# A change to a kernel

A Trainium2 kernel in raw Bass. Each change is traced through the code before it is run; then its result is given, and at the end why.

## The inputs

From the reference program:

~~~python
D_MODEL = 1024
BATCH = 1
SEQ = 512
DEPTH = 1
HEAD_DIM = 64
FOX_HEADS = 8
SB_HEADS = 4
POOL_GROUPS = 4
POOL_WINDOWS = (2, 4, 8, 16)
POOL_GROUP_DIM = 64
FOX_W = FOX_HEADS * HEAD_DIM
SB_W = SB_HEADS * HEAD_DIM
POOL_W = POOL_GROUPS * POOL_GROUP_DIM
D_MIX = FOX_W + POOL_W + SB_W
Q_BLOCK = 128
EPS = 1e-6
NEG = -1e30
IN_SPLITS = (
    FOX_W, FOX_W, FOX_W, FOX_W,
    FOX_HEADS,
    POOL_W, POOL_W,
    SB_W, SB_W, SB_W, SB_W,
)
D_IN = sum(IN_SPLITS)
DEPTH_2 = 2
N_A_LAYERS = DEPTH_2 // 2
N_B_LAYERS = DEPTH_2 - N_A_LAYERS
M_HEADS = 4
M_DV = D_MODEL // M_HEADS
M_DK = M_DV // 2
M_CHUNK = 64
GATE_CAP = 15.0
M_QK_W = M_HEADS * M_DK
M_V_W = M_HEADS * M_DV
M_IN_COLS = 2 * M_QK_W + 2 * M_V_W + 2 * M_HEADS
M_SPLITS = [M_QK_W, 2 * M_QK_W, 2 * M_QK_W + M_V_W, 2 * M_QK_W + 2 * M_V_W, 2 * M_QK_W + 2 * M_V_W + M_HEADS]
A_HEAD_DIM = 64
A_Q_HEADS = D_MODEL // A_HEAD_DIM
A_KV_HEADS = 4
A_GROUP = A_Q_HEADS // A_KV_HEADS
WINDOW = 128
PLE_DIM = 256
def setup_inputs(seed=0):
    out = dict(first_inputs(seed))
    for name, value in second_inputs(seed + 1).items():
        if name != "x":
            out[name + "_2"] = value
    return out
def setup_inputs(seed=0):
    import zlib
    import numpy as np
    out = dict(_drawn_inputs(seed))
    spreads = {}
    factors = {'norm_g': 4.388,
     'q_norm_g': 31.036,
     'k_norm_g': 26.308,
     'pool_scale': 22.882,
     'a_b_igate_2': 200.0,
     'a_head_norm_g_2': 200.0,
     'kv_b_2': 8.0,
     'b_b_q_2': 47.857,
     'b_sinks_2': 8.0,
     'b_b_o_2': 4.247,
     'ple_b_gate_2': 8.0,
     'a_b_fgate_2': 8.0}
    for name, (base, spread) in spreads.items():
        noise = np.random.default_rng([zlib.crc32(name.encode()), seed]).standard_normal(out[name].shape)
        drawn = base * np.exp(spread * noise) if base else spread * noise
        out[name] = __import__('jax').numpy.asarray(drawn.astype(out[name].dtype))
    for name, factor in factors.items():
        out[name] = (out[name] * factor).astype(out[name].dtype)
    return out
~~~

## The kernel

This version passes the check below. Parts that the changes do not touch are left out, as marked.

~~~python
from contextlib import ExitStack
import numpy as np
import concourse.bass as bass
from concourse import mybir
F32 = mybir.dt.float32
F32R = mybir.dt.float32r
I32 = mybir.dt.int32
BF16 = mybir.dt.bfloat16
ACT = mybir.ActivationFunctionType
ALU = mybir.AluOpType
P = 128
T = 512
NT = T // P
D = 1024
KD = D // P
D_FF = 4 * D
HALF_FF = D_FF // 2 // P
HD = 64
FOX_HEADS, SB_HEADS, POOL_GROUPS = 8, 4, 4
M_HEADS, M_DK, M_DV = 4, 128, 256
Q_HEADS = 16
POOL_WINDOWS = (2, 4, 8, 16)
PAD = POOL_WINDOWS[-1]
ROPE_DIM, ROPE_THETA = 16, 500000.0
ROPE_APART = 32
ALPHA = float((2 * 2) ** 0.25)
EPS, LN_EPS, CAP = 1e-6, 1e-5, 15.0
QK_SCALE = HD ** -0.5
NEG = -1e30
RAW_SLOTS, W_SLOTS = 2, 4
X_PARTS = 4
# ... lines 32 to 47 stand in the diff
PHASES += [(n.format(1), t, b, e) for n, t, b, e in _MLP]
class Phase:
    def __init__(self, first, tiles, per_tile, act_before, dve_before, reader):
        self.first, self.tiles, self.per_tile, self.reader = first, tiles, per_tile, reader
        self.blocks = int(tiles * per_tile)
        self.last = first + self.blocks
        self.act_before, self.dve_before = act_before, dve_before
        self.before = act_before if reader == "act" else dve_before
        self.bank_read = {}
def plan():
    out, block, act, dve, held = {}, 0, 0, 0, {}
    for name, tiles, per_tile, reader in PHASES:
        ph = out[name] = Phase(block, tiles, per_tile, act, dve, reader)
        ph.bank_read = dict(held)
        banks = VALUE_BANKS.get(name, [i % ACC for i in range(tiles)])
# ... lines 63 to 68 left out
PLAN, N_BLOCKS = plan()
def constant_columns():
# ... lines 71 to 81 left out
    count = np.minimum(np.arange(PAD)[None, None, :] + 1.0, window[:, :, None])
# ... lines 83 to 95 left out
    at, cols = {}, []
    for name, a in parts.items():
        a = np.asarray(a, np.float32)
        at[name] = (sum(x.shape[1] for x in cols), a.shape[1])
        cols.append(a)
    return at, np.ascontiguousarray(np.concatenate(cols, 1))
CONST_AT, CONSTANTS = constant_columns()
# ... lines 103 to 112 left out
def grouped(eng, n, step, group=4):
    full = n // group
# ... lines 115 to 128 left out
def build(nc, x, weights, constants, params, positions, ple_in, out):
    with ExitStack() as ctx:
        def sb(name, shape, dt=F32, where=None):
            if where is None:
                return ctx.enter_context(nc.sbuf_tensor(name, shape, dt, side="right"))
            return where.enter_context(nc.sbuf_tensor(name, shape, dt, side="left"))
        def sem(name):
            return ctx.enter_context(nc.semaphore(name))
        X = sb("X", [P, KD, T])
        A_hi = sb("A_hi", [P, KD, T], F32R, ctx)
        A_lo = sb("A_lo", [P, KD, T], F32R, ctx)
        W_raw = sb("W_raw", [P, RAW_SLOTS, KD * P])
        W_hi = sb("W_hi", [P, W_SLOTS, KD * P], F32R, ctx)
        W_lo = sb("W_lo", [P, W_SLOTS, KD * P], F32R, ctx)
        CONST = sb("CONST", [P, CONSTANTS.shape[1]])
        PARAM = sb("PARAM", [P, N_PARAMS])
# ... lines 145 to 149 left out
        SMALL = sb("SMALL", [P, 64])
# ... lines 151 to 158 left out
        with ExitStack() as part:
# ... lines 160 to 170 left out
            with ExitStack() as sub:
# ... lines 172 to 175 left out
                PR, PT = sb("PR", [P, 2, T], F32, sub), sb("PT", [P, 4, T], F32, sub)
# ... lines 177 to 186 left out
        with ExitStack() as part:
            MQK = sb("MQK", [P, 8, T], F32, part)
            V2 = sb("V2", [P, NT, M_HEADS, M_DV + 1], F32, part)
            with ExitStack() as sub:
                X1_hi, X1_lo = sb("X1_hi", [P, T], F32R, sub), sb("X1_lo", [P, T], F32R, sub)
            O2 = sb("O2", [P, 8, T], F32, part)
            MCOL = sb("MCOL", [P, NT, 2, M_HEADS], F32, part)
            DEC = sb("DEC", [P, M_HEADS, PACKED], F32, part)
            STATS = sb("STATS", [P, M_HEADS, NT, 6], F32, part)
# ... lines 196 to 201 stand in the diff
                SELECT_B = sb("SELECT_B", [68, M_HEADS * P], BF16, sub)
        with ExitStack() as part:
            QK3 = sb("QK3", [P, 10, T], F32, part)
            V3 = sb("V3", [P, NT, 2, P], F32, part)
            RAWQ = sb("RAWQ", [P, 2, T], F32, part)
# ... lines 207 to 220 left out
        PS = ctx.enter_context(nc.psum_tensor("PS", [P, 8, T], F32))
        def const(name, width=None, row=slice(None), skip=0):
            at, full = CONST_AT[name]
            return CONST[row, at + skip:at + skip + (width or full)]
        def param(name, i=0, rows=slice(None)):
            at = PARAM_AT[name][0]
            return PARAM[rows, at + i:at + i + 1]
# ... lines 228 to 232 left out
        w_hi, w_lo = sem("w_hi"), sem("w_lo")
        raw_hi, raw_lo = sem("raw_hi"), sem("raw_lo")
        block_done = sem("block_done")
        sums_read = {"act": sem("sums_read_act"), "dve": sem("sums_read_dve")}
        by_act, by_dve = sums_read["act"], sums_read["dve"]
        a_hi, a_lo = sem("a_hi"), sem("a_lo")
# ... lines 239 to 241 left out
        stats_done, mean_ready = sem("stats_done"), sem("mean_ready")
        var_ready, sd_ready = sem("var_ready"), sem("sd_ready")
        rstd_cols, rstd_ready = sem("rstd_cols"), sem("rstd_ready")
        mean_cols, mean_held, tokens_summed = sem("mean_cols"), sem("mean_held"), sem("tokens_summed")
# ... lines 246 to 252 stand in the diff
        ones_set = sem("ones_set")
        rows_zeroed = sem("rows_zeroed")
        mix_ready = sem("mix_ready")
        gated = sem("gated")
# ... lines 257 to 259 left out
        qk_sq, qk_lo, qk_ms, qk_sd, qk_normed = (sem("qk_" + n) for n in ("sq", "lo", "ms", "sd", "normed"))
        sb_att_later = sem("sb_att_later")
        head_mean_in, minus_in = sem("head_mean_in"), sem("minus_in")
        fox_soft, fox_rows, fox_gates_in = sem("fox_soft"), sem("fox_rows"), sem("fox_gates_in")
# ... lines 264 to 269 stand in the diff
            sem("m_" + n) for n in ("spread", "dec", "scored", "w", "weighed", "var", "sd", "normed", "turned"))
        m_scaled = sem("m_scaled")
        late_gates = sem("late_gates")
        x1_hi, x1_lo = sem("x1_hi"), sem("x1_lo")
        half_gated, half_embedded = sem("half_gated"), sem("half_embedded")
        HALVES, HALF_BANKS = (slice(0, 2 * P), slice(2 * P, T)), (3, 5)
# ... lines 276 to 322 left out
        def packed_scores(h, j=None, skip=0):
            banks = PS[:, 3:6, :] if h % 2 == 0 else PS[:, 0:3, :]
# ... lines 325 to 328 left out
        def packed(buffer, slot, j=None, skip=0, width=None):
# ... lines 330 to 365 left out
        A_STAGE = {n: i for i, n in enumerate(["norm", "mixed1", "x1", "mixed2", "ln0", "ln1", "ple0", "mixed3",
# ... lines 367 to 415 left out
        def _(pe):
            def product(phase, hi, lo, ready, ready_at, beside=None, woven=False,
                        between=None, by_halves=False, apart=False, order=range(KD)):
                ph = PLAN[phase]
                per = max(1, int(ph.per_tile))
                def bank_free(i):
                    if i in ph.bank_read:
                        reader, count = ph.bank_read[i]
                        pe.wait_ge(sums_read[reader], count)
                def low_products(k):
# ... lines 426 to 430 left out
                    for i in range(WOVEN):
                        slot = (ph.first + i) % W_SLOTS
                        done = pe.matmul(PS[:, i, :], W_hi[:, slot, k * P:k * P + P], moving, start=False,
# ... lines 434 to 436 left out
                def weave():
# ... lines 438 to 457 left out
                    if apart:
                        pe.wait_ge(a_lo, ready_at + KD)
                def tile_by_halves(j):
                    slot = (ph.first + j) % W_SLOTS
                    pe.wait_ge(sums_read[ph.reader], ph.before + j - ACC + 1)
                    pe.wait_ge(w_lo, ph.first + j + 1)
                    for half, bank in zip(HALVES, HALF_BANKS):
                        for k in range(KD):
# ... lines 466 to 468 left out
                            done = pe.matmul(PS[:, bank, half], W_hi[:, slot, w], lo[:, k, half], start=False,
                                             stop=k == KD - 1)
                        done.then_inc(half_gated if half is HALVES[0] else block_done, 1)
                def tile(i, j):
# ... lines 473 to 484 left out
                    else:
                        pe.wait_ge(sums_read[ph.reader], ph.before + i - ACC + 1)
                    for b in range(per):
                        slot = (ph.first + j * per + b) % W_SLOTS
                        pe.wait_ge(w_lo, i * per + (ph.first + b + 1))
                        for count, k in enumerate(order):
# ... lines 491 to 495 left out
                            first, last = at == 0, at == per * KD - 1
                            pe.matmul(PS[:, bank, :], W_hi[:, slot, w], hi[:, kk, :], start=first, stop=False)
                            pe.matmul(PS[:, bank, :], W_lo[:, slot, w], hi[:, kk, :], start=False, stop=False)
                            done = pe.matmul(PS[:, bank, :], W_hi[:, slot, w], lo[:, kk, :], start=False, stop=last)
                        done.then_inc(block_done, 1)
                    if beside and not early(i, 1):
                        beside(i - 1)
                grouped(pe, ph.tiles, tile, ACC)
                if beside:
# ... lines 505 to 511 stand in the diff
                    w = slice(k % 2 * T, k % 2 * T + T)
                    if k == 0 and banks[t] in ph.bank_read:
                        reader, count = ph.bank_read[banks[t]]
                        pe.wait_ge(sums_read[reader], count)
                    out = PS[:, banks[t], :]
                    pe.matmul(out, A_hi[:, k, tokens], W_hi[:, slot, w], start=k == 0, stop=False)
                    pe.matmul(out, A_hi[:, k, tokens], W_lo[:, slot, w], start=False, stop=False)
                    return pe.matmul(out, A_lo[:, k, tokens], W_hi[:, slot, w], start=False, stop=k == KD - 1)
                for b in range(ph.tiles - 1):
                    pe.wait_ge(w_lo, ph.first + b + 1)
                    for k in (2 * b, 2 * b + 1):
# ... lines 523 to 534 stand in the diff
                    slot, tokens = (ph.first + b) % W_SLOTS, slice(t * P, t * P + P)
                    w = slice(k % 4 * 2 * P, (k % 4 + 1) * 2 * P)
                    out = PS[:, banks[t // 2], t % 2 * 2 * P:(t % 2 + 1) * 2 * P]
                    first, last = k == 0 and t % 2 == 0, k == KD - 1
                    pe.matmul(out, B_hi[:, k, tokens], W_hi[:, slot, w], start=first, stop=False, skip_group_check=True)
                    pe.matmul(out, B_hi[:, k, tokens], W_lo[:, slot, w], start=False, stop=False, skip_group_check=True)
                    return pe.matmul(out, B_lo[:, k, tokens], W_hi[:, slot, w], start=False, stop=last,
                                     skip_group_check=True)
                pe.wait_ge(w_lo, ph.first + 1)
                for t in range(NT):
                    for k in range(4):
                        done = multiply(0, t, k)
                done.then_inc(block_done, 1)
                between()
                pe.wait_ge(w_lo, ph.first + 2)
                for t in range(NT):
                    for k in range(4, KD):
                        done = multiply(1, t, k)
                    if t == 1:
                        done.then_inc(v3_summed, 1)
                done.then_inc(block_done, 1)
# ... lines 556 to 572 left out
            def raw_product():
# ... lines 574 to 577 left out
                def low_weights(k):
                    if k == 0:
                        pe.wait_ge(w_lo, 1)
# ... lines 581 to 608 left out
                for i in range(1, ph.tiles):
# ... lines 610 to 613 left out
                    for k in range(KD):
# ... lines 615 to 618 left out
                        done = pe.matmul(PS[:, bank, :], W_lo[:, slot, w], R_hi[:, k, :], start=False, stop=k == KD - 1)
# ... lines 620 to 774 left out
            def late_tile(i, bank, tiles=range(KD)):
# ... lines 776 to 778 left out
                for k in tiles:
# ... lines 780 to 782 left out
                    done = pe.matmul(PS[:, bank, :], W_hi[:, slot, w], A_lo[:, k, :], start=False, stop=k == KD - 1)
# ... lines 784 to 790 left out
            def stick_breaking():
                def scores(c):
# ... lines 793 to 801 left out
                    for j in range(NT):
                        for h in (2 * c, 2 * c + 1):
                            mm = pe.matmul(packed_scores(h, j)[:, 0:P], IDENT_B[:], BEFORE_B[:], start=False, stop=True,
                                           skip_group_check=True)
                    mm.then_inc(sb_scored, 1)
                def sums(h):
                    def add(part, j):
                        moving = packed(part, h % 2, j)
                        mm = pe.matmul(packed_scores(h, j), MINUS_R[:, 0, :], moving, start=False, stop=True,
                                       skip_group_check=True)
# ... lines 812 to 844 left out
                pe.wait_ge(by_act, late + 4)
# ... lines 846 to 852 left out
                sums(2)
                sums(3)
                pe.wait_ge(by_act, late + 6)
                pool_product(1)
                weigh(1)
            def memory_columns():
                pe.wait_ge(m_rows, 1)
                for t in range(NT):
                    for r in range(2):
                        mm = pe.transpose(PS[:, 6, (t * 2 + r) * M_HEADS:(t * 2 + r + 1) * M_HEADS],
                                          ROWS[:, r * 3, t * P:t * P + P], const("ident", M_HEADS, slice(0, M_HEADS)))
                mm.then_inc(m_cols_turned, 1)
            def spread_maxima(h):
                if h == 0:
                    pe.wait_ge(m_rows, 2)
                if h == 1:
                    pe.wait_ge(m_cols, 1)
                if h >= 2:
                    pe.wait_ge(m_dec, h - 1)
                plain = spread_bank(h)
                for bank in (plain, plain + 1):
                    pe.matmul(PS[:, bank, :], SELECT_B[:, h * P:h * P + P], PARTS_B[:], start=True, stop=True)
                for t in range(NT):
                    mm = pe.matmul(PS[:, plain + 1, t * P:t * P + P], IDENT_B[:], PAST_B[:], start=False,
                                   stop=True, skip_group_check=True)
                mm.then_inc(m_spread, 1)
            def matrix_memory():
                def scores(h):
                    if h >= 2:
                        pe.wait_ge(m_w, h)
                    for j in (1, 3, 2, 0):
                        if h == 0 and j == 0:
                            pe.wait_ge(by_act, PLAN["out2"].act_before)
# ... lines 886 to 900 left out
                for h in range(M_HEADS):
                    if h + 1 < M_HEADS:
                        scores(h + 1)
                    else:
                        pe.wait_ge(m_w, M_HEADS)
# ... lines 906 to 936 left out
            def from_a(phase, stage, beside=None, woven=False, between=None, by_halves=False, apart=False, order=range(KD)):
                product(phase, A_hi, A_lo, a_lo, KD * A_STAGE[stage], beside=beside, woven=woven,
                        between=between, by_halves=by_halves, apart=apart, order=order)
            def from_embedded(phase, beside=None, woven=False):
                product(phase, B_hi, B_lo, a_lo, KD * A_STAGE["ple0"], beside=beside, woven=woven)
            def project(l, half, i, k):
                ph = PLAN[f"proj{l}" + half]
                slot, bank = ph.first % W_SLOTS, PROJECTION_BANKS[i]
                if k == 0:
                    if i == 0:
                        pe.wait_ge(p_lo, l + 1)
                        pe.wait_ge(w_lo, ph.first + 1)
                    if bank in ph.bank_read:
                        reader, count = ph.bank_read[bank]
                        pe.wait_ge(sums_read[reader], count)
# ... lines 952 to 955 left out
                if k == 1:
                    mm.then_inc(block_done if i == ph.tiles - 1 else proj_part, 1)
# ... lines 958 to 965 left out
            from_a("sbfg1", "norm", lambda i: [head_norm(i), head_norm(i + 1)] if i in (0, 2, 4, 6) else None)
            pe.wait_ge(qk_normed, 8)
            value_product("v1", v1_summed)
            pe.wait_ge(fox_gates_in, 96)
            pe.wait_ge(qk_normed, 8)
            pe.wait_ge(by_act, PLAN["v1"].before)
            forgetting_attention()
# ... lines 973 to 988 stand in the diff
            between_tiles = {1: (4, 5), 3: (6, 7)}
            from_a("out2", "mixed2", woven=True,
                   between=lambda k: [turn_memory(f) for f in between_tiles.get(k, ())])
            layer_stats(0)
            mlp(0)
            embed(0)
            from_embedded("rope3", woven=True)
# ... lines 996 to 1001 left out
        def _(act):
            own = Own(act, act_own)
            held, tables = [0], [8]
            def sums(phase, step):
                ph = PLAN[phase]
                def tile(i, j):
                    act.wait_ge(block_done, (i + 1) * int(ph.per_tile) + ph.first)
                    step(i, PS[:, j % ACC, :], ph.before + i)
                grouped(act, ph.tiles, tile, ACC)
            def split(source, k, stage, ready, at):
                act.wait_ge(ready, at)
                act.activation(A_hi[:, k, :], source, ACT.Copy).then_inc(a_hi, 1)
# ... lines 1014 to 1030 left out
            def first_norm():
# ... lines 1032 to 1034 left out
                for k in range(KD):
                    if k % (KD // X_PARTS) == 0:
                        act.wait_ge(x_in[k // (KD // X_PARTS)], 16)
                    act.activation(R_hi[:, k, :], X[:, k, :], ACT.Identity, scale=param("norm_g", k)).then_inc(raw_hi, 1)
# ... lines 1039 to 1086 left out
            def token_values(phase, finished, dst):
                ph = PLAN[phase]
                for t in range(NT):
                    if t < NT - 1:
                        act.wait_ge(finished, t + 1)
                    else:
                        act.wait_ge(block_done, ph.last)
                    groups = dst(t).shape[1]
                    act.activation(dst(t), PS[:, VALUE_BANKS[phase][t], :].rearrange("p (g c) -> p g c", g=groups),
                                   ACT.Copy).then_inc(by_act, 1)
# ... lines 1097 to 1174 left out
            def stick_breaking():
# ... lines 1176 to 1181 left out
                def softplus_pair(c):
# ... lines 1183 to 1191 left out
                    for h in (2 * c, 2 * c + 1):
                        z = packed(ATT, h % 2)
                        act.activation(z, z, ACT.Ln, bias=1.0).then_inc(sb_soft, 1)
                def softplus_hi(h):
                    act.wait_ge(sb_sp1, h + 1)
                    act.activation(packed(SP_hi, h % 2), packed(ATT, h % 2), ACT.Copy).then_inc(sb_sp_hi, 1)
                def late_gate_in(at, i, gates):
                    ph = PLAN["late1"]
                    act.wait_ge(block_done, ph.first + at + i + 1)
                    act.activation(G1[:, gates + i, :], PS[:, (6, 7)[(i + at // 4) % 2], :], ACT.Copy).then_inc(by_act, 1)
                def late_silu(at, gates):
                    act.wait_ge(by_act, PLAN["late1"].before + at + 2)
# ... lines 1204 to 1229 left out
                for k, count in ((7, 6), (4, 7), (5, 8)):
                    split(mixed1(k), k, 1, mix_ready, KD + count)
            def late_value(i):
                ph = PLAN["late1"]
# ... lines 1234 to 1243 stand in the diff
                log_one_plus_exp(MG[fg, 0, :], MG[fg, 2, :]).then_inc(m_soft, 1)
                act.wait_ge(m_log_f, 1)
                act.activation(ROWS[:, 3, :], MG[fg, 1, :], ACT.Copy).then_inc(m_shifted, 1)
            def memory_columns():
                act.wait_ge(m_cols_turned, 1)
                cols = PS[:, 6, 0:NT * 2 * M_HEADS].rearrange("p (t r h) -> p t r h", t=NT, r=2)
                act.activation(MCOL[:, :, 0, :], cols[:, :, 0, :], ACT.Copy)
                act.activation(MCOL[:, :, 1, :], cols[:, :, 1, :], ACT.Exp, scale=-2.0).then_inc(m_cols, 1)
                act.wait_ge(m_cols, 1)
            def decays(heads):
                for h in heads:
                    act.wait_ge(m_spread, h + 1)
                    plain = spread_bank(h)
                    for j in range(NT):
                        u = MCOL[:, j, 0, h:h + 1]
                        if j + 1 < NT:
                            act.activation(packed(DEC, h, j, P), PS[:, plain, (j + 1) * P:T], ACT.Exp, bias=u)
                        last = act.activation(packed(DEC, h, j, 0, P), PS[:, plain + 1, j * P:j * P + P], ACT.Exp, bias=u)
                    last.then_inc(m_dec, 1)
            def matrix_memory():
                load_table(ACT.Sqrt)
                def normed(h, half):
# ... lines 1266 to 1269 left out
                    for i in (2 * half, 2 * half + 1):
                        act.activation(H2F[:, h, i, :], memory_out(h, i), ACT.Identity,
                                       scale=SMALL[:, 12 + 4 * h + i:13 + 4 * h + i],
                                       bias=SMALL[:, 48 + i:49 + i]).then_inc(m_normed, 1)
# ... lines 1274 to 1286 left out
            def squares(phase, n, ple=None):
# ... lines 1288 to 1291 left out
                for i in range(KD):
                    if ple is not None and i == 4:
                        act.wait_ge(ple_got, 16 * (ple + 1))
                        act.activation(P_hi[:], RELU[:], ACT.Copy).then_inc(p_hi, 1)
# ... lines 1296 to 1299 left out
            def layer_norm(n, g, b, stage):
# ... lines 1301 to 1313 left out
                for k in range(KD):
                    act.wait_ge(normed, KD * n + k + 1)
                    act.activation(A_hi[:, k, :], X[:, k, :], ACT.Identity, scale=param(g, k), bias=param(b, k)).then_inc(a_hi, 1)
                    act.activation(X[:, k, :] if k else PS[:, 5, :], X[:, k, :], ACT.Identity, scale=param(g, k),
                                   bias=param(b, k)).then_inc(x_ready, 1)
                    if k == 3:
                        act.activation(X[:, 0, :], X[:, 0, :], ACT.Identity, scale=param(g, 0),
                                       bias=param(b, 0)).then_inc(x_home, 1)
# ... lines 1322 to 1342 left out
            def embed(l):
                layer_norm(2 * l + 1, f"mlp_g{l}", f"mlp_b{l}", f"ln{2 * l + 1}")
                def embedded_split(i):
                    act.wait_ge(by_dve, PLAN["gate0"].before + i + 1)
                    act.activation(B_hi[:, i, :], X[:, i, :], ACT.Copy).then_inc(a_hi, 1)
                def gate(i, bank, at):
                    act.activation(bank, bank, ACT.Sigmoid, bias=param(f"ple_b{l}", i)).then_inc(gate_open, 1)
# ... lines 1350 to 1358 left out
                for i in range(KD - 1):
                    act.wait_ge(block_done, ph.first + i + 1)
# ... lines 1361 to 1363 left out
                act.wait_ge(block_done, ph.last)
                gate(KD - 1, PS[:, HALF_BANKS[1], HALVES[1]], None)
            def rope(i, bank, at):
                if i >= 2:
                    act.wait_ge(roped, i - 1)
                for to in range(0, P, ROPE_APART):
                    rows, swapped = slice(to, to + ROPE_APART), slice(to ^ ROPE_APART, (to ^ ROPE_APART) + ROPE_APART)
                    last = act.activation(PS[rows, 4 + i % 2, :], bank[swapped], ACT.Identity,
                                          bias=param("b_rope", i, swapped))
                last.then_inc(rope_swapped, 1)
                act.activation(RAWQ[:, i % 2, :], bank, ACT.Identity, bias=param("b_rope", i)).then_inc(by_act, 1)
# ... lines 1375 to 1378 left out
            act.wait_ge(by_act, PLAN["v1"].before)
# ... lines 1380 to 1394 left out
            act.wait_ge(by_dve, PLAN["out1"].before + 1)
            act.activation(X1_hi[:], X[:, 0, :], ACT.Copy).then_inc(x1_hi, 1)
            act.wait_ge(block_done, PLAN["out1"].last)
            for k in [*range(1, KD), 0]:
# ... lines 1399 to 1419 stand in the diff
            squares("out2", 0, 0)
            layer_norm(0, "mix_g0", "mix_b0", "ln0")
            mlp(0)
            embed(0)
# ... lines 1424 to 1432 left out
        def _(dve):
            own = Own(dve, dve_own)
            def low_part(k, stage_at, source, count=None):
                dve.wait_ge(a_hi, (k if count is None else count) + (stage_at + 1))
                dve.tensor_tensor(A_lo[:, k, :], source, A_hi[:, k, :].bitcast(F32), ALU.subtract).then_inc(a_lo, 1)
# ... lines 1438 to 1701 left out
                dve.tensor_scalar(PX[:, c, PAD:], PS[:, 7 - c, :], param("pool_scale", c), None,
                                  ALU.mult).then_inc(pool_read, 1)
# ... lines 1704 to 1723 left out
                    dve.scalar_tensor_tensor(out=mixed1(4 + c), in0=PS[:, 7 - c, :], scalar=param("pool_scale", c),
                                             in1=G1[:, 4 + c, :], op0=ALU.mult, op1=ALU.mult).then_inc(mix_ready, 1)
# ... lines 1726 to 1816 left out
            def mlp(l):
                for half, letter in enumerate("ab"):
                    base, ph = HALF_FF * (2 * l + half), PLAN[f"up{l}{letter}"]
                    def tile(i, j):
                        slot = j % 2
                        dve.wait_ge(by_act, i + (ph.before + 1))
# ... lines 1823 to 1833 left out
            def embedded_low(k):
                dve.wait_ge(a_hi, KD * A_STAGE["ple0"] + k + 1)
                dve.tensor_tensor(B_lo[:, k, :], X[:, k, :], B_hi[:, k, :].bitcast(F32), ALU.subtract).then_inc(a_lo, 1)
            def embed(l):
                def embed_tile(i, bank, tokens, count):
                    dve.wait_ge(gate_open, count)
                    dve.tensor_tensor(bank, bank, projection(i)[:, tokens], ALU.mult).then_inc(gated, 1)
                    dve.wait_ge(gated, count)
                    return dve.tensor_tensor(X[:, i, tokens], X[:, i, tokens], bank, ALU.add)
                for i in range(KD - l):
                    embed_tile(i, PS[:, i % ACC, :], slice(0, T), KD * l + i + 1).then_inc(by_dve, 1)
                    if l == 0 and i == WOVEN - 1:
                        for k in range(WOVEN):
                            embedded_low(k)
                    elif l == 0 and i >= WOVEN:
                        embedded_low(i)
                if l == 1:
                    embed_tile(KD - 1, PS[:, HALF_BANKS[0], HALVES[0]], HALVES[0], 2 * KD).then_inc(half_embedded, 1)
# ... lines 1852 to 1857 stand in the diff
                dve.tensor_scalar(MG[:, 2, :], MG[:, 1, :], CAP, None, ALU.mult).then_inc(m_capped, 1)
                dve.wait_ge(m_soft, 1)
                dve.scalar_tensor_tensor(out=MG[fg, 1, :], in0=MG[fg, 2, :], scalar=0.0, in1=MG[fg, 0, :], op0=ALU.min,
                                         op1=ALU.subtract).then_inc(m_log_f, 1)
                dve.wait_ge(m_shifted, 1)
                own(running_sum(ROWS[:, 1, :], ROWS[:, 3, :]))
                own.wait()
                own(dve.tensor_tensor(ROWS[:, 0, :], MG[0:M_HEADS, 2, :], ROWS[:, 1, :], ALU.subtract))
                own.wait()
                own(dve.tensor_tensor_scan(ROWS[:, 2, :], ROWS[:, 0, :], ROWS[:, 0, :], 0.0, ALU.max, ALU.max))
                own.wait()
                dve.tensor_tensor(ROWS[:, 3, :], ROWS[:, 1, :], ROWS[:, 2, :], ALU.add).then_inc(m_rows, 1)
                own(dve.tensor_copy(PARTS_B[0:M_HEADS, :], ROWS[:, 2, :]))
                own.wait()
                own(dve.tensor_tensor(REST[fg, :], ROWS[:, 2, :], PARTS_B[0:M_HEADS, :], ALU.subtract))
                own.wait()
                own(dve.tensor_copy(PARTS_B[fg, :], REST[fg, :]))
                own(dve.memset(V2[:, :, :, M_DV:M_DV + 1], 1.0))
                own.wait()
                dve.tensor_tensor(PARTS_B[64:64 + M_HEADS, :], REST[fg, :], PARTS_B[fg, :], ALU.subtract).then_inc(m_rows, 1)
# ... lines 1878 to 1950 left out
            def copy_constants():
                dve.wait_ge(c_rest, 16)
                dve.tensor_copy(HEAD_MEAN_R[:], const("head_mean")).then_inc(head_mean_in, 1)
                dve.tensor_copy(MINUS_R[:, 0, :], const("minus_later"))
                dve.tensor_copy(MINUS_R[:, 1, :], const("minus_one")).then_inc(minus_in, 1)
                dve.tensor_copy(IDENT_B[:], const("ident"))
# ... lines 1957 to 1974 left out
            for count, k in enumerate([*range(1, KD), 0]):
                dve.wait_ge(a_hi, KD * A_STAGE["x1"] + count + 1)
                dve.tensor_tensor(A_lo[:, k, :], X[:, k, :], A_hi[:, k, :].bitcast(F32), ALU.subtract).then_inc(a_lo, 1)
# ... lines 1978 to 1993 left out
def _blocks(w):
    k, m = w.shape
    if m % P:
        w = np.concatenate([w, np.zeros((k, P - m % P), w.dtype)], 1)
        m = w.shape[1]
    return w.reshape(k // D, KD, P, m // P, P).transpose(3, 0, 2, 1, 4).reshape(-1, P, D)
# ... lines 2000 to 2005 stand in the diff
    a = {k: np.asarray(v) for k, v in a.items()}
    wi = a["w_in"][0]
# ... lines 2008 to 2024 stand in the diff
        proj = w.transpose(2, 1, 3, 0, 4).reshape(2, P, D)
        yield proj[0:1]
        up, down = a["mlp_w_up_2"][l], a["mlp_w_down_2"][l]
        half = D_FF // 2
        for s in (0, half):
            yield _blocks(up[:, s:s + half])
            yield _blocks(down[s:s + half])
        yield proj[1:2]
        yield _blocks(a["ple_w_gate_2"][l])
    stream += list(mlp(0))
    stream += [_blocks(w) for w in (a["kv_w_2"][:, k_rope], a["b_w_q_2"][0][:, q_rope])]
    stream += [_token_blocks(a["kv_w_2"][:, 256:512]), _blocks(a["b_w_o_2"][0][q_cols])]
    stream += list(mlp(1))
    def col(v, at=0):
# ... lines 2039 to 2046 stand in the diff
        pool[r, g // 2, r] = a["w_pool"][0, g]
    sinks = np.broadcast_to(a["b_sinks_2"][0][np.array(Q_ORDER)][None, :], (P, Q_HEADS))
    parts = {
# ... lines 2050 to 2056 stand in the diff
        "w_pool": pool.reshape(P, -1),
    }
    for l in range(2):
        parts[f"mix_g{l}"] = _columns(a["mix_ln_g_2"][l])
        parts[f"mix_b{l}"] = _columns(a["mix_ln_b_2"][l])
        parts[f"mlp_g{l}"] = _columns(a["mlp_ln_g_2"][l])
        parts[f"mlp_b{l}"] = _columns(a["mlp_ln_b_2"][l])
# ... lines 2064 to 2084 left out
~~~

## The check

Each version is built for the chip and then run in the instruction-level simulator with its race detector on. The run must end, and the outputs must be finite and agree with the reference within bounds. A version can fail by a data race, a semaphore race, a deadlock, NaN or inf, wrong values, a read of memory that it has not written, or a refusal by the build. The simulator fills memory that was never written with NaN and refuses most reads of bytes that still belong to an earlier tile. The race detector takes semaphore waits and drains, with what follows from them, as order. Queue order serves between TensorE's matmuls and transposes, except in the row-tile case below; on another engine it does not order a compute instruction's write after an earlier compute instruction's read, whatever the distance. It also counts as data races, when nothing orders them, two engines on one PSUM bank and 32-partition quadrant, reads included; two matmuls from different row tiles of one tiling mode into one bank and quadrant; and two Pool instructions in which different Q7 cores both read or both write the same 16 partitions, the cores being counted from each operand's start partition. A wait on an engine's compute instruction covers its earlier compute instructions. Most reads of SBUF or PSUM bytes last written under another tensor's name are refused, padding included.

## Change 1, to the kernel above

~~~diff
--- before.py
+++ after.py
@@ -32,16 +32,17 @@
 WOVEN = 3
 ACC = 4
 PROJECTION_BANKS = (0, 1, 3, 7)
-VALUE_BANKS = {"v1": (4, 5, 6, 7), "v2a": (1, 2, 3, 0), "v2b": (4, 5, 6, 7), "v3": (6, 7)}
+VALUE_BANKS = {"v1": (4, 5, 6, 7), "v2g": (4, 5, 6, 7), "v2a": (0, 1, 2, 3), "v2c": (6, 7), "v3": (6, 7)}
 VALUE_BANKS.update({f"proj{l}{half}": PROJECTION_BANKS for l in range(2) for half in "ab"})
 PACKED_AT = {0: 0, 1: T, 3: T + 3 * P, 2: 2 * T}
 PACKED = 2 * T + 2 * P
+NARROW_TILES, NARROW_WIDTH = 3, 2 * P + 8
 OUT1_ORDER = (0, 1, 2, 3, 6, 7, 4, 5)
 _MLP = [("proj{0}a", 4, 0.25, "act"), ("up{0}a", 16, 1, "act"), ("down{0}a", 8, 2, "dve"), ("up{0}b", 16, 1, "act"),
         ("down{0}b", 8, 2, "dve"), ("proj{0}b", 4, 0.25, "act"), ("gate{0}", 8, 1, "dve")]
 PHASES = [("qk1", 8, 1, "dve"), ("sbfg1", 11, 1, "act"), ("v1", 4, 1, "act"),
           ("late1", 6, 1, "act"), ("out1", 8, 1, "dve"),
-          ("qk2", 9, 1, "act"), ("v2a", 4, 1, "act"), ("v2b", 4, 1, "act"), ("o2", 8, 1, "act"),
+          ("v2g", 4, 0.75, "act"), ("v2a", 4, 1, "act"), ("v2c", 2, 1, "act"), ("qk2", 8, 1, "act"), ("o2", 8, 1, "act"),
           ("out2", 8, 1, "dve")]
 PHASES += [(n.format(0), t, b, e) for n, t, b, e in _MLP]
 PHASES += [("rope3", 10, 1, "act"), ("v3", 2, 1, "dve"), ("out3", 8, 1, "dve")]
@@ -196,6 +197,7 @@
             AGGR = sb("AGGR", [P, M_HEADS, NT, 2], F32, part)
             with ExitStack() as sub:
                 MG = sb("MG", [36, 3, T], F32, sub)
+                GATES = sb("GATES", [P, 2, NT, P // NT], F32, sub)
                 ROWS = sb("ROWS", [M_HEADS, 4, T], F32, sub)
                 REST = sb("REST", [36, T], F32, sub)
                 PARTS_B = sb("PARTS_B", [68, T], BF16, sub)
@@ -246,7 +248,7 @@
         centred, normed, x_ready, x_home = sem("centred"), sem("normed"), sem("x_ready"), sem("x_home")
         act_own, dve_own = sem("act_own"), sem("dve_own")
         turned = sem("turned")
-        v1_summed, v2a_summed, v2b_summed = sem("v1_summed"), sem("v2a_summed"), sem("v2b_summed")
+        v1_summed, v2g_summed, v2a_summed, v2c_summed = (sem(n + "_summed") for n in ("v1", "v2g", "v2a", "v2c"))
         v3_summed = sem("v3_summed")
         v_ready = sem("v_ready")
         zeroed, hold_set = sem("zeroed"), sem("hold_set")
@@ -264,6 +266,7 @@
         pooled, pool_done, pool_read = sem("pooled"), sem("pool_done"), sem("pool_read")
         sb_scored, sb_soft, sb_sp1, sb_sp_hi, sb_sp_lo, sb_summed, sb_att, sb_weighed = (
             sem("sb_" + n) for n in ("scored", "soft", "sp1", "sp_hi", "sp_lo", "summed", "att", "weighed"))
+        m_cleared, m_gates_turned, m_gates_taken = (sem("m_" + n) for n in ("cleared", "gates_turned", "gates_taken"))
         m_tanh, m_capped, m_soft, m_log_f, m_shifted, m_rows, m_cols_turned, m_cols = (
             sem("m_" + n) for n in ("tanh", "capped", "soft", "log_f", "shifted", "rows", "cols_turned", "cols"))
         m_spread, m_dec, m_scored, m_w, m_weighed, m_var, m_sd, m_normed, m_turned = (
@@ -505,7 +508,7 @@
                     beside(ph.tiles - 1)
             def beside_bank(i):
                 return 4 + i % 2
-            def value_product(phase, finished):
+            def value_product(phase, finished, between=None):
                 ph, banks = PLAN[phase], VALUE_BANKS[phase]
                 def multiply(b, t, k):
                     slot, tokens = (ph.first + b) % W_SLOTS, slice(t * P, t * P + P)
@@ -523,12 +526,74 @@
                         for t in range(NT):
                             done = multiply(b, t, k)
                     done.then_inc(block_done, 1)
+                    if between and b == 0:
+                        between()
                 b = ph.tiles - 1
                 pe.wait_ge(w_lo, ph.first + b + 1)
                 for t in range(NT):
                     for k in (2 * b, 2 * b + 1):
                         done = multiply(b, t, k)
                     done.then_inc(block_done if t == NT - 1 else finished, 1)
+            def memory_values_and_gates():
+                ph, stage_at = PLAN["v2g"], KD * A_STAGE["x1"]
+                def multiply(k, t):
+                    slot, tokens = (ph.first + k // NARROW_TILES) % W_SLOTS, slice(t * P, t * P + P)
+                    w = slice(k % NARROW_TILES * NARROW_WIDTH, (k % NARROW_TILES + 1) * NARROW_WIDTH)
+                    bank = VALUE_BANKS["v2g"][t]
+                    if k == 0:
+                        reader, count = ph.bank_read[bank]
+                        pe.wait_ge(sums_read[reader], count)
+                    hi, lo = (A_hi[:, k, tokens], A_lo[:, k, tokens]) if k else (X1_hi[:, tokens], X1_lo[:, tokens])
+                    out = PS[:, bank, 0:NARROW_WIDTH]
+                    pe.matmul(out, hi, W_hi[:, slot, w], start=k == 0, stop=False)
+                    pe.matmul(out, hi, W_lo[:, slot, w], start=False, stop=False)
+                    return pe.matmul(out, lo, W_hi[:, slot, w], start=False, stop=k == KD - 1)
+                pe.wait_ge(by_act, PLAN["late1"].before + PLAN["late1"].tiles)
+                for k in range(KD):
+                    if k:
+                        pe.wait_ge(a_lo, stage_at + k)
+                    else:
+                        pe.wait_ge(x1_lo, 1)
+                    if k % NARROW_TILES == 0:
+                        pe.wait_ge(w_lo, ph.first + k // NARROW_TILES + 1)
+                    if k // NARROW_TILES == KD // NARROW_TILES:
+                        continue
+                    for t in range(NT):
+                        done = multiply(k, t)
+                    if k % NARROW_TILES == NARROW_TILES - 1:
+                        done.then_inc(block_done, 1)
+                for t in range(NT):
+                    for k in range(KD // NARROW_TILES * NARROW_TILES, KD):
+                        done = multiply(k, t)
+                    done.then_inc(block_done if t == NT - 1 else v2g_summed, 1)
+                pe.wait_ge(a_lo, stage_at + KD)
+            def turn_memory_gates():
+                pe.wait_ge(by_act, PLAN["v2g"].before + NT)
+                for r in range(2):
+                    mm = pe.transpose(PS[:, 4, r * P:r * P + P], GATES[:, r].rearrange("p t c -> p (t c)"), const("ident"))
+                mm.then_inc(m_gates_turned, 1)
+            def memory_values():
+                ph, banks = PLAN["v2c"], VALUE_BANKS["v2c"]
+                def multiply(b, t, k):
+                    slot, tokens = (ph.first + b) % W_SLOTS, slice(t * P, t * P + P)
+                    w = slice(k % 4 * 2 * P, (k % 4 + 1) * 2 * P)
+                    out = PS[:, banks[t // 2], t % 2 * 2 * P:(t % 2 + 1) * 2 * P]
+                    first, last = k == 0 and t % 2 == 0, k == KD - 1
+                    pe.matmul(out, A_hi[:, k, tokens], W_hi[:, slot, w], start=first, stop=False, skip_group_check=True)
+                    pe.matmul(out, A_hi[:, k, tokens], W_lo[:, slot, w], start=False, stop=False, skip_group_check=True)
+                    return pe.matmul(out, A_lo[:, k, tokens], W_hi[:, slot, w], start=False, stop=last,
+                                     skip_group_check=True)
+                for b in range(ph.tiles):
+                    pe.wait_ge(w_lo, ph.first + b + 1)
+                    for t in range(NT):
+                        if b == 0 and t % 2 == 0:
+                            reader, count = ph.bank_read[banks[t // 2]]
+                            pe.wait_ge(sums_read[reader], count)
+                        for k in range(4 * b, 4 * b + 4):
+                            done = multiply(b, t, k)
+                        if b and t == 1:
+                            done.then_inc(v2c_summed, 1)
+                    done.then_inc(block_done, 1)
             def window_values(between):
                 ph, banks = PLAN["v3"], VALUE_BANKS["v3"]
                 def multiply(b, t, k):
@@ -973,16 +1038,17 @@
             stick_breaking()
             from_a("out1", "mixed1", order=OUT1_ORDER)
             def decays_beside(i):
-                if i == 5:
+                if i == 2:
                     memory_columns()
-                if i in (6, 8):
-                    spread_maxima(i - 6)
-                    spread_maxima(i - 5)
-            from_a("qk2", "x1", decays_beside, woven=True, apart=True)
-            value_product("v2a", v2a_summed)
+                if i in (4, 6):
+                    spread_maxima(i - 4)
+                    spread_maxima(i - 3)
+            memory_values_and_gates()
+            value_product("v2a", v2a_summed, turn_memory_gates)
+            memory_values()
+            from_a("qk2", "x1", decays_beside)
+            from_a("o2", "x1")
             pe.wait_ge(m_dec, M_HEADS)
-            value_product("v2b", v2b_summed)
-            from_a("o2", "x1")
             pe.wait_ge(by_act, PLAN["o2"].before + KD - 1)
             matrix_memory()
             pe.wait_ge(mix_ready, 2 * KD + 2)
@@ -1234,10 +1300,27 @@
                 act.wait_ge(qk_ms, 8)
                 act.wait_ge(block_done, ph.first + i + 1)
                 act.activation(SQ[:, i, :], PS[:, (SPREAD_BANK, 2)[i], :], ACT.Copy).then_inc(by_act, 1)
-            def memory_gates_in(bank):
-                act.activation(MG[:, 0, :], bank[0:36], ACT.Identity, bias=param("b_gates", 0, slice(0, 36))).then_inc(by_act, 1)
+            def memory_values_and_gates():
+                ph = PLAN["v2g"]
+                act.wait_ge(m_cleared, 1)
+                for t in range(NT):
+                    if t < NT - 1:
+                        act.wait_ge(v2g_summed, t + 1)
+                    else:
+                        act.wait_ge(block_done, ph.last)
+                    bank = VALUE_BANKS["v2g"][t]
+                    act.activation(V2[:, t, M_HEADS - 1, 0:M_DV], PS[:, bank, 0:M_DV], ACT.Copy)
+                    act.activation(GATES[:, :, t, 0:M_HEADS], PS[:, bank, M_DV:M_DV + 2 * M_HEADS].rearrange("p (r h) -> p r h", r=2),
+                                   ACT.Copy).then_inc(by_act, 1)
+            def memory_gates_in():
+                act.wait_ge(m_gates_turned, 1)
+                for t in range(NT):
+                    rows, tokens = slice(t * P // NT, t * P // NT + M_HEADS), slice(t * P, t * P + P)
+                    for r in range(2):
+                        act.activation(MG[32 * r:32 * r + M_HEADS, 0, tokens], PS[rows, 4, r * P:r * P + P], ACT.Identity,
+                                       bias=param("b_gates", r, rows)).then_inc(m_gates_taken, 1)
             def memory_gates():
-                act.wait_ge(by_act, PLAN["qk2"].act_before + 1)
+                act.wait_ge(m_gates_taken, 2 * NT)
                 act.activation(MG[:, 1, :], MG[:, 0, :], ACT.Tanh, scale=1.0 / CAP).then_inc(m_tanh, 1)
                 act.wait_ge(m_capped, 1)
                 fg = slice(32, 32 + M_HEADS)
@@ -1399,21 +1482,25 @@
                 split(X[:, k, :], k, 2, by_dve, PLAN["out1"].before + k + 1)
             qk_into = into(lambda i: MQK[:, 2 * i if i < M_HEADS else 2 * (i - M_HEADS) + 1, :], ACT.Copy)
             def gates_qk(i, bank, at):
-                if i == 0:
-                    memory_gates_in(bank)
+                qk_into(i, bank, at)
+                if i == 3:
+                    memory_columns()
+                if i == 5:
+                    decays((0, 1))
+                if i == 7:
+                    decays((2, 3))
+            memory_values_and_gates()
+            memory_gates_in()
+            memory_gates()
+            token_values("v2a", v2a_summed, lambda t: V2[:, t, 0:2, 0:M_DV])
+            for g in range(2):
+                if g == 0:
+                    act.wait_ge(v2c_summed, 1)
                 else:
-                    qk_into(i - 1, bank, at)
-                if i == WOVEN - 1:
-                    memory_gates()
-                if i == 6:
-                    memory_columns()
-                if i == 7:
-                    decays((0, 1))
-                if i == 8:
-                    decays((2, 3))
+                    act.wait_ge(block_done, PLAN["v2c"].last)
+                act.activation(V2[:, 2 * g:2 * g + 2, 2, 0:M_DV],
+                               PS[:, VALUE_BANKS["v2c"][g], :].rearrange("p (t c) -> p t c", t=2), ACT.Copy).then_inc(by_act, 1)
             sums("qk2", gates_qk)
-            for phase, finished, heads in (("v2a", v2a_summed, slice(0, 2)), ("v2b", v2b_summed, slice(2, 4))):
-                token_values(phase, finished, lambda t: V2[:, t, heads, 0:M_DV])
             sums("o2", into(lambda i: O2[:, i, :], ACT.Sigmoid))
             matrix_memory()
             act.wait_ge(m_weighed, NT * M_HEADS)
@@ -1852,6 +1939,8 @@
                     embed_tile(KD - 1, PS[:, HALF_BANKS[1], HALVES[1]], HALVES[1], 2 * KD + 1).then_inc(by_dve, 1)
             def memory_gates():
                 fg = slice(32, 32 + M_HEADS)
+                dve.memset(GATES[:], 0.0)
+                dve.memset(MG[:, 0, :], 0.0).then_inc(m_cleared, 1)
                 own(dve.memset(PARTS_B[:], 0.0))
                 own(dve.tensor_scalar(SELECT_B[:], const("select", row=slice(0, 68)), -1.0, None, ALU.mult))
                 dve.wait_ge(m_tanh, 1)
@@ -2000,6 +2089,11 @@
 def _token_blocks(w):
     k = D // w.shape[1]
     return w.reshape(KD // k, k, P, D // k).transpose(0, 2, 1, 3).reshape(KD // k, P, D)
+def _narrow_blocks(w):
+    full = np.zeros((NARROW_TILES * NARROW_TILES * P, NARROW_WIDTH), w.dtype)
+    full[:D] = w
+    full = full.reshape(NARROW_TILES, NARROW_TILES, P, NARROW_WIDTH).transpose(0, 2, 1, 3).reshape(NARROW_TILES, P, -1)
+    return np.concatenate([full, np.zeros((NARROW_TILES, P, D - full.shape[2]), w.dtype)], 2)
 def _columns(v):
     return np.asarray(v).reshape(-1, P).T
 def lay_out(a):
@@ -2008,17 +2102,15 @@
     edges = np.cumsum([0, 512, 512, 512, 512, 8, 256, 256, 256, 256, 256, 256])
     fq, fk, fv, fg, ff, px, pg, sq, sk, sv, sg = (wi[:, s:e] for s, e in zip(edges[:-1], edges[1:]))
     wm = a["a_w_in_2"][0]
-    gates2 = np.zeros((D, P), wm.dtype)
-    gates2[:, 0:4] = wm[:, 3072:3076]
-    gates2[:, 32:36] = wm[:, 3076:3080]
     q_cols = np.concatenate([np.arange(h * HD, h * HD + HD) for h in Q_ORDER])
     half, rest = ROPE_DIM // 2, ROPE_DIM + ROPE_APART - ROPE_DIM // 2
     in_head = np.concatenate([np.arange(0, half), np.arange(ROPE_DIM, rest), np.arange(half, ROPE_DIM), np.arange(rest, HD)])
     q_rope = np.concatenate([h * HD + in_head for h in Q_ORDER])
     k_rope = np.concatenate([h * HD + in_head for h in range(256 // HD)])
     stream = [_blocks(w) for w in (fq, fk, ff, sq, sk, px, fg)] + [_token_blocks(fv)]
-    stream += [_blocks(w) for w in (sv, sg, pg, a["w_out"][0], gates2, wm[:, 0:1024])]
-    stream += [_token_blocks(wm[:, 1024:1536]), _token_blocks(wm[:, 1536:2048])]
+    stream += [_blocks(w) for w in (sv, sg, pg, a["w_out"][0])]
+    stream += [_narrow_blocks(np.concatenate([wm[:, 1792:2048], wm[:, 3072:3080]], 1)), _token_blocks(wm[:, 1024:1536])]
+    stream += [_token_blocks(wm[:, 1536:1792]), _blocks(wm[:, 0:1024])]
     stream += [_blocks(w) for w in (wm[:, 2048:3072], a["a_w_out_2"][0])]
     def mlp(l):
         w = a["ple_w_proj_2"][l].reshape(2, P, 2, 4, P)
@@ -2039,8 +2131,7 @@
         c = np.zeros((P, 1), np.float32)
         c[at:at + v.size, 0] = v
         return c
-    b_gates = col(a["a_b_igate_2"][0])
-    b_gates[32:36, 0] = a["a_b_fgate_2"][0]
+    b_gates = [sum(col(a[n][0], t * P // NT) for t in range(NT)) for n in ("a_b_igate_2", "a_b_fgate_2")]
     pool = np.zeros((P, 2, P), np.float32)
     for g in range(POOL_GROUPS):
         r = slice(g % 2 * HD, g % 2 * HD + HD)
@@ -2050,7 +2141,7 @@
         "norm_g": _columns(a["norm_g"]), "b_f": col(a["b_f"][0]),
         "q_norm_g": np.concatenate([a["q_norm_g"][0]] * 2)[:, None],
         "k_norm_g": np.concatenate([a["k_norm_g"][0]] * 2)[:, None],
-        "pool_scale": _columns(a["pool_scale"]), "b_gates": np.concatenate([b_gates, b_gates], 1),
+        "pool_scale": _columns(a["pool_scale"]), "b_gates": np.concatenate(b_gates, 1),
         "head_g": _columns(a["a_head_norm_g_2"]),
         "b_rope": _columns(np.concatenate([a["kv_b_2"][k_rope], a["b_b_q_2"][0][q_rope]])),
         "b_v": np.broadcast_to(a["kv_b_2"][256:512][None, :], (P, 2 * P)), "sinks": sinks, "b_o": _columns(a["b_b_o_2"]),
~~~

### Trace

1. Diff, hunk by hunk.
- Tables: v2g on banks 4-7, v2a on 0-3, v2c on 6,7. `qk2` drops to 8 tiles and moves after v2c. v2g has 4 tiles at 0.75, so 3 blocks.
- GATES [P,2,4,32] is added, 1 KiB per partition.
- New semaphores: v2g_summed, v2c_summed, m_cleared, m_gates_turned, m_gates_taken.
- PE: `value_product` gains `between`; memory_values_and_gates, turn_memory_gates (bank 4) and memory_values are new.
- PE order: v2g, v2a, v2c, qk2 with memory_columns at beside 2 and spreads at 4 and 6, then o2, then the m_dec wait.
- ACT: gates go via GATES, transpose, MG; V2 is filled from three phases; decays move to i = 5, 7.
- DVE: memsets of GATES and MG row 0.
- Host: narrow blocks, stream order, b_gates columns.

2. Host layout of v2g. 264 columns times 3 is 792, padded to 1024. Rows are padded to 9*128, and `transpose(0, 2, 1, 3)` puts k = 3b+c at column c*264 of block b. PE reads slot `k // 3` and column `k % 3 * 264`, skipping k = 8. The output of 264 fp32 fits one bank. Stream order is narrow 3, v2a 4, v2c 2, qk 8, which equals PHASES.

3. Are the A operands ready? DVE's order is k = 1..7, 0 with counts 1..8. PE waits `stage_at + k` for k = 1 (count 1), k = 4 (4) and k = 7 (7), each exact. For k = 0 it uses X1_hi/X1_lo after `x1_lo, 1`. After v2g, `pe.wait_ge(a_lo, stage_at + KD)` covers A_lo[:,0]. X1 lies under O2's space, but ACT writes O2 only after o2 blocks, which PE finishes later than v2g.

4. Does v2g's loop emit 3 block_done? k = 2 and k = 5 increment; k = 6, 7 hit `continue` (6//3 = 2 = 8//3). The final t loop increments v2g_summed for t = 0,1,2 and block_done at t = 3. The total is 3, matching the plan.

5. Banks 4-7 before v2g: PE waits for all six late1 reads. Out1 already needed every mixed1 part, hence the stick-breaking and pool results. Out1 itself is on banks 0-3, so DVE's remaining reads do not touch 4-7.

6. GATES and MG initialisation. DVE writes both, then m_cleared; ACT waits m_cleared before filling GATES columns 0:4. DVE's call site is left out; its dependence on older tensors at those addresses cannot be read in full. ACT writes only rows 0-3 and 32-35 of MG row 0; rows 4-31 are zeros from the memset, so Tanh over 36 rows reads written data.

7. The gate transpose: `by_act` at v2g.before + 4 covers all GATES writes. Row 32t+h, column token, lands in bank 4 at r*128. ACT reads rows starting at 0, 32, 64, 96 and writes MG at 0 or 32. Bias is column r of b_gates at the same rows, filled by `col(a[n][0], t * P // NT)`. Eight increments meet `2 * NT`. Bank 4's v2g values were read before the transpose by the same wait.

8. Deadlock check. PE turns the gates after v2a block 0; ACT before that needs only v2g and m_cleared. ACT's memory_gates then waits for DVE's m_capped, which needs m_tanh. PE goes on with v2a without needing ACT, because banks 0-3 are held by DVE's out1 reads. No cycle shows.

9. v2c accumulation. Bank 6 takes t = 0 then t = 1, with start only at t = 0, k = 0. The Trainium skill's PSUM page says a first matmul clears bits over the whole bank and quadrants and a later unflagged one overwrites where clear; t = 1 columns therefore overwrite, then add. Block 1 adds k = 4..7 for both. v2c_summed comes after t = 1, when bank 6 is complete. Bank waits name v2g's ACT reads of 6 and 7. V2 heads: 0,1 from v2a, 2 from v2c, 3 from v2g. Columns 1024:1536, 1536:1792 and 1792:2048 agree.

10. Who protects bank 6 after v2c? ACT reads it in `PS[:, VALUE_BANKS["v2c"][g], :]` with g = 0 and increments by_act to v2c.before+1; bank 7 gives +2. qk2.before is v2c.before+2.
PE then runs qk2. Tiles 0-3 use banks 0-3, whose last readers are v2a's four ACT reads; bank 3's count is v2a.before+4 = v2c.before. Only tile 4 reaches `ph.before + i - ACC + 1` = v2c.before+3, a wait past the v2c reads.
`beside(i - 1)` runs at the end of tile i, so beside(2) runs after tile 3. ACT's `if i == 3: memory_columns()` agrees with that placement. memory_columns transposes into `PS[:, 6, ...]`, before tile 4's wait.

11. Does another wait close it? `pe.wait_ge(m_rows, 1)` follows DVE's m_shifted wait. ACT issues m_shifted in memory_gates, before token_values("v2a") and before the v2c reads. It therefore covers ACT only up to memory_gates. a_lo at stage x1 is older. Weight waits come from an engine whose code is left out; the printed ACT stream between v2c and qk2 holds no weight split. Tile's lines 473-484 are partly left out; the visible bank_free names only the tile's own bank. In the old order, bank 6 had no value product immediately before memory_columns: v2b on 4-7 came after the decays, and tile 6 had already waited on by_act.
So PE's write of bank 6 and ACT's read of bank 6, all partitions, have no ordering edge. A slow ACT could also lose v2c values for tokens 0-255 of head 2.

12. Remaining places. spread_maxima(0) and (1) run after tile 5, whose by_act wait passes v2c; bank 6/7 is further guarded by m_cols. spread(2), (3) run after tile 7 with m_dec waits of 1 and 2, which ACT supplies at i = 5. ACT at i = 7 does decays (2,3) after its block, with no cycle. The m_dec wait now comes before matrix_memory, and o2 uses only banks 0-3.

13. Weighing. Addressing, counts and layouts close. The open item is the bank 6 write-after-read between TensorE and ScalarE, present on every schedule as a missing edge, though the time gap of four tiles makes wrong values unlikely. The detector goes by waits, so a data race is the forecast; the remaining doubt is the unprinted tile lines.

Verdict before the run: it fails with a data race (chance of passing: 24 in 100).

### Result

The version failed with a data race.

~~~text
PsumBankConflict: PSUM bank conflict (core 0): PE WRITE(PS) and the earlier Activation READ(PS) both use PSUM bank 6, partitions 0-31, and nothing orders them: the earlier instruction is Activation instruction #206 and engine PE is only synchronized with Activation instructions through #205.
Prior Instruction I-7734 : ACT Activation wait:S[v2c_summed]>=1 out=[dt.float32@V2_set+514:[[4112, 128], [1028, 2], [1, 256]]] in=[dt.float32@PS_set+3072:[[4096, 128], [1, 512]], 0, 1, 0] func=ActivationFunctionType.Copy  update:S[sums_read_act]++1
Current Instruction I-2196 :  PE Matmult wait:S[m_rows]>=1 out=[dt.float32@PS_set+3072:[[4096, 128], [1, 4]]] in=[dt.float32@CONST_set:[[2083, 4], [1, 4]], dt.float32@ROWS_set:[[2048, 4], [1, 128]]] start_tensor_calc=True stop_tensor_calc=True is_transpose=True tile_size=(32, 128) tile_position=(0, 0) 
~~~

## Trying a fix

Step 10 found it. Activation #206, waiting `v2c_summed`, is the v2c read of bank 6; the tensor engine's order reaches only #205, v2a's last read. The transpose waiting `m_rows` needs `by_act` at `PLAN["v2c"].before + 1`, placed in `memory_columns`, ahead of tile 4's wait.

~~~diff
--- before.py
+++ after.py
@@ -922,4 +922,5 @@
                 weigh(1)
             def memory_columns():
+                pe.wait_ge(by_act, PLAN["v2c"].before + 1)
                 pe.wait_ge(m_rows, 1)
                 for t in range(NT):
~~~

The added count is reached by the bank 6 read itself, so the transposes follow it. Bank 7 is released by tile 4's wait at `PLAN["v2c"].before + 3`, before any spread. ScalarE reaches the read after `v2c_summed`, which TensorE has already issued, so no cycle arises. The remaining risk is a fault this one hid, in the spreads, the moved `m_dec` wait or the memory reused after GATES; the printed counts close there, so passing is likelier than not. Chance of passing: 77 in 100.

The patched version passed the check.

The run confirms that one wait in `memory_columns` orders the transposes after the bank 6 copy, and that no second fault was hidden behind it; the patched version was not run on a chip. It cures the fault and adds no more order than needed: count +1 is that copy's own. Only the overlap of the two accesses is given up. That #205 is v2a's last read follows from the printed ScalarE order; which tensor-engine wait reaches it rests on the left-out tile lines.

## Why change 1 failed

The deciding rule, that two engines on one PSUM bank and quadrant must be ordered, is the check's own and is also in the Trainium skill's PSUM page. That page records error 1004 and wrong reads when such accesses overlap. Four tiles lie between v2c's last matmul and the transposes, which makes an overlap unlikely on a chip, yet nothing excludes it (not run). The order that the message shows reaches only the read just before the bank 6 copy.

Before the change, `memory_columns` ran after qk2's tile 6, behind that tile's `by_act` wait, and v2b filled bank 6 only later.

The trace in hindsight. The forecast before the run was right, and for the right cause. Steps 10 and 11 decided it, and the pass of the patched version bears them out.

Step 11 is too wide, for an overwrite by a PE that runs ahead, in "could also lose v2c values for tokens 0-255 of head 2". The transposes write 4 * 2 * 4 = 32 columns of bank 6, so the overwrite reaches tokens 0-127 and the first 32 value columns. A read that collides with them may still return wrong values elsewhere in the copy.

Step 12's "bank 6/7 is further guarded by m_cols" rested on the unprinted `spread_bank`; the printed `m_cols` wait is at h == 1 only. Step 6 left the DVE call site open, and the passing run reports no fault there.

The message settles the doubt about the left-out tile lines: they give PE no order that reaches the bank 6 copy.

To carry over. When phases are reordered so that a value product fills a PSUM bank just before a side routine writes that bank, check that the side routine's own waits, or earlier ones on its engine, cover the last read of that bank, directly or through other waits. A tile's wait covers only the reads up to its own count.
